# A change to a kernel

A Trainium2 kernel in raw Bass. Each change is traced through the code before it is run; then its result is given, and at the end why.

## The inputs

From the reference program:

~~~python
D_MODEL = 1024
BATCH = 1
SEQ = 1024
DEPTH = 2
DEC_BATCH = 1
DEC_SEQ = 1024
PAST_LEN = 128
N_MIXERS = 2
HEAD_DIM = 64
N_HEADS_A = 16
DILATIONS = ((128, 1), (512, 4), (2048, 16))
N_DIL = len(DILATIONS)
DIL_BLOCK_Q = 64
N_BUCKETS = 32
T5_MAX_DISTANCE = 1024
N_HEADS_B = 16
GRID_W = 64
NA_KH = 8
NA_KW = 16
NA_COL_BLOCK = 16
NA_KEY_COLS = NA_COL_BLOCK + NA_KW
N_GROUPS = 4
EXPERTS_PER_GROUP = 8
N_EXPERTS = N_GROUPS * EXPERTS_PER_GROUP
TOP_K = 2
D_EXPERT = 512
ALPHA = (2 * DEPTH) ** 0.25
BETA = (8 * DEPTH) ** -0.25
N_A_LAYERS = (DEPTH + 1) // 2
N_B_LAYERS = DEPTH // 2
LN_EPS = 1e-5
NEG_INF = -1e30
kernel_name = "hybrid_dilated_neighbourhood_hmoe_encoder"
_drawn_inputs = setup_inputs
def setup_inputs(seed: int = 0) -> dict:
    key = jax.random.key(seed)
    ks = jax.random.split(key, 17)
    f32 = jnp.float32
    def nrm(k, shape, scale):
        return jax.random.normal(k, shape, f32) * scale
    da = N_HEADS_A * HEAD_DIM
    db = N_HEADS_B * HEAD_DIM
    return {
        "x_prompt": nrm(ks[0], (BATCH, SEQ, D_MODEL), 1.0),
        "x_sample": nrm(ks[1], (DEC_BATCH, DEC_SEQ, D_MODEL), 1.0),
        "t5_table": nrm(ks[2], (N_BUCKETS, N_HEADS_A), 0.5),
        "w_qkv_a": nrm(ks[3], (N_A_LAYERS, D_MODEL, N_DIL * 3 * da), D_MODEL ** -0.5),
        "w_o_a": nrm(ks[4], (N_A_LAYERS, da, D_MODEL), BETA * da ** -0.5),
        "w_qkv_b": nrm(ks[5], (N_B_LAYERS, D_MODEL, 3 * db), D_MODEL ** -0.5),
        "w_o_b": nrm(ks[6], (N_B_LAYERS, db, D_MODEL), BETA * db ** -0.5),
        "rpb_b": nrm(ks[7], (N_B_LAYERS, N_HEADS_B, 2 * NA_KH - 1, 2 * NA_KW - 1), 0.5),
        "ln_g": 1.0 + nrm(ks[8], (DEPTH, 2, D_MODEL), 0.02),
        "ln_b": nrm(ks[9], (DEPTH, 2, D_MODEL), 0.02),
        "w_rg": nrm(ks[10], (DEPTH, D_MODEL, N_GROUPS), D_MODEL ** -0.5),
        "b_rg": nrm(ks[11], (DEPTH, N_GROUPS), 0.01),
        "w_re": nrm(ks[12], (DEPTH, D_MODEL, N_EXPERTS), D_MODEL ** -0.5),
        "b_re": nrm(ks[13], (DEPTH, N_EXPERTS), 0.01),
        "w1": nrm(ks[14], (DEPTH, N_EXPERTS, D_MODEL, D_EXPERT), D_MODEL ** -0.5),
        "w3": nrm(ks[15], (DEPTH, N_EXPERTS, D_MODEL, D_EXPERT), D_MODEL ** -0.5),
        "w2": nrm(ks[16], (DEPTH, N_EXPERTS, D_EXPERT, D_MODEL), BETA * D_EXPERT ** -0.5),
    }
def setup_inputs(seed=0):
    import zlib
    import numpy as np
    out = dict(_drawn_inputs(seed))
    spreads = {}
    factors = {'t5_table': 2.685, 'b_rg': 7.175, 'b_re': 6.652}
    for name, (base, spread) in spreads.items():
        noise = np.random.default_rng([zlib.crc32(name.encode()), seed]).standard_normal(out[name].shape)
        drawn = base * np.exp(spread * noise) if base else spread * noise
        out[name] = __import__('jax').numpy.asarray(drawn.astype(out[name].dtype))
    for name, factor in factors.items():
        out[name] = (out[name] * factor).astype(out[name].dtype)
    return out
~~~

## The kernel

This version passes the check below. Parts that the changes do not touch are left out, as marked.

~~~python
from contextlib import ExitStack, contextmanager
import math
import numpy as np
import concourse.bass as bass
from concourse import mybir
F32 = mybir.dt.float32
F32R = mybir.dt.float32r
BF16 = mybir.dt.bfloat16
I32 = mybir.dt.int32
U32 = mybir.dt.uint32
ALU = mybir.AluOpType
ACT = mybir.ActivationFunctionType
AX = mybir.AxisListType
P = 128
D = 1024
KC = D // P
# ... lines 17 to 21 left out
HALF = 512
HEADS = 16
HD = 64
# ... lines 25 to 50 left out
W13_PIECES = 8
# ... lines 52 to 131 left out
    def sem(name):
        taken.append(nc.alloc_semaphore(f"{tag}_{name}"))
        return taken[-1]
# ... lines 135 to 139 left out
def project_qkv(nc, tag, x, w, ident, classes, qT, kT, v, clear=(), bias=None, late=None):
    with ExitStack() as ctx:
        def sb(name, shape, dt=F32):
            return ctx.enter_context(nc.sbuf_tensor(f"{tag}_{name}", shape, dt))
        sem = ctx.enter_context(phase_semaphores(nc, tag))
        n_g = len(classes)
        PASSES = SEQ // HALF
        KH = KC // 2
        COLS = HALF // 2
        PRODUCTS = 7
# ... lines 150 to 162 left out
        x_hi = sb("x_hi", [P, PRODUCTS, KH, HALF], F32R)
        x_lo = sb("x_lo", [P, PRODUCTS, KH, HALF], F32R)
# ... lines 165 to 171 left out
        ps_x = ctx.enter_context(nc.psum_tensor(f"{tag}_ps_x", [P, 2, KH, P], F32))
# ... lines 173 to 276 left out
        with nc.Block() as block:
            @block.gpsimd
            def _(pool):
# ... lines 280 to 333 left out
                def norm_late_rows():
                    pool.memset(late_power[:], -0.5).then_inc(late_ready, 1)
                    pool.wait_ge(x_turned, TILES_OF_PASS)
# ... lines 337 to 355 left out
                if bias:
                    diagonal_bias()
                    pool.wait_ge(x_turned, TILES_OF_PASS)
# ... lines 359 to 363 left out
                if clear:
                    zeros = x_rows[:, 0, 0, 0:2 * P]
                    pool.wait_ge(x_turned, ALL_TILES)
# ... lines 367 to 375 left out
            def _(sp):
                def load_x(c):
# ... lines 378 to 382 left out
                    if x_before(c) is not None:
                        sp.wait_ge(x_turned, x_before(c) + 1)
# ... lines 385 to 400 left out
                def store_result(n, m, u):
# ... lines 402 to 414 left out
                    def store_parts(part, joined, done):
                        part = part[:, u, :].rearrange("c (r i) -> c r i", r=r)
                        if joined:
                            sp.dma_start(rows[HD:3 * HD], part).then_inc(done, 16)
                        else:
                            sp.dma_start(rows[0:HD], part[0:HD]).then_inc(done, 16)
                            sp.dma_start(rows[3 * HD:4 * HD], part[HD:P]).then_inc(done, 16)
# ... lines 422 to 454 left out
            def _(pe):
                def turn(c):
# ... lines 457 to 463 left out
                    for k in range(KH):
                        done = pe.transpose(ps_x[:, c % 2, k, :], x_place(c)[:, 0, bass.ts(k, P)], ident[:])
                    done.then_inc(x_turned, 1)
                def product(p):
# ... lines 468 to 473 left out
                    for u in range(2):
# ... lines 475 to 482 left out
                        for piece in range(1 if kind < 2 else 2):
                            out = bank if kind < 2 else bank[:, bass.ts(piece, COLS)]
                            for k in range(KH):
                                if kind < 2:
                                    own, all_ = bass.ts(u, P), slice(0, HALF)
                                    parts = ((w_hi[:, slot, k, own], x_hi[:, m, k, all_]),
                                             (w_hi[:, slot, k, own], x_lo[:, m, k, all_]),
                                             (w_lo[:, slot, k, own], x_hi[:, m, k, all_]))
                                else:
                                    toks = bass.ts(2 * u + piece, P)
                                    parts = ((x_hi[:, m, k, toks], w_hi[:, slot, k, :]),
                                             (x_hi[:, m, k, toks], w_lo[:, slot, k, :]),
                                             (x_lo[:, m, k, toks], w_hi[:, slot, k, :]))
# ... lines 496 to 520 left out
            def scale_of(kind):
                return HD ** -0.5 if kind == 0 else 1.0
            @block.scalar
            def _(act):
                def w_high(p):
# ... lines 526 to 536 left out
                    act.activation(w_hi[:, p % W_RING], src, ACT.Copy).then_inc(w_hi_done, 1)
                def x_high(c):
# ... lines 539 to 541 left out
                    act.wait_ge(x_turned, c + 1)
                    act.activation(x_hi[:, m, :, bass.ts(t, P)], ps_x[:, c % 2], ACT.Copy).then_inc(x_hi_done, 1)
                def begin(p, u):
# ... lines 545 to 553 left out
                    for row, col in (((0, 0), (1, 1)), ((1, 0),), ((0, 1),))[m]:
                        act.activation(result(row, col, u), ps_out[:, (2 * p + u) % BANKS, :], ACT.Copy
                                       ).then_inc(begun, 1)
                def late_sum(i):
# ... lines 558 to 562 left out
                    act.activation(late_unused, late_rows[i % LATE_RING], ACT.Copy, accum_out=late_total[:, i % 2]
# ... lines 564 to 571 left out
                def finish(p):
# ... lines 573 to 577 left out
                    for u in range(2):
# ... lines 579 to 588 left out
                        act.activation(in_class_order(r, stage[:, u, :].bitcast(F32R), True),
                                       in_class_order(r, result(seq, side, u), False), ACT.Copy, scale=scale_of(kind)
# ... lines 591 to 616 left out
            def _(dve):
                def w_sum(p):
# ... lines 619 to 627 left out
                    dve.tensor_tensor(w_whole[:], w_raw[:, raw_of(n, first_block)],
                                      w_raw[:, raw_of(n, second)], ALU.add if sign > 0 else ALU.subtract
                                      ).then_inc(w_summed, 1)
                def w_low(p):
# ... lines 632 to 635 left out
                    dve.tensor_tensor(w_lo[:, p % W_RING], whole, w_hi[:, p % W_RING].bitcast(F32), ALU.subtract
                                      ).then_inc(w_lo_done, 1)
                def x_low(c):
                    h, m, t = x_tile(c)
                    dve.wait_ge(x_hi_done, c + 1)
                    dve.tensor_tensor(x_lo[:, m, :, bass.ts(t, P)], ps_x[:, c % 2],
                                      x_hi[:, m, :, bass.ts(t, P)].bitcast(F32), ALU.subtract).then_inc(x_lo_done, 1)
                def add(out, a, b, op):
                    dve.tensor_tensor(out, a, b, op).then_inc(added, 1)
                def gather_parts(p, u):
# ... lines 646 to 650 left out
                    if m in (1, 2):
# ... lines 652 to 655 left out
                        add(result(1, 1, u), result(1, 1, u), result(row, col, u),
                            (ALU.subtract, ALU.add)[m - 1])
                        return
                    dve.wait_ge(out_done, 2 * p + u + 1)
                    if m in (4, 5):
                        if m == 5:
                            dve.wait_ge(added, adds_before(p - 1) + 2 * u + 1)
                        add(result(0, 0, u), result(0, 0, u), bank, (ALU.add, ALU.subtract)[m - 4])
# ... lines 664 to 677 left out
                    dve.sem_inc(completed, 1)
                def low_parts(p):
# ... lines 680 to 685 left out
                    for u in range(2):
# ... lines 687 to 690 left out
                        dve.scalar_tensor_tensor(
                            out=in_class_order(r, stage_lo[:, u, :].bitcast(F32R), True),
                            in0=in_class_order(r, result(row, col, u), False), scalar=scale_of(kind),
                            in1=in_class_order(r, stage[:, u, :], True), op0=ALU.mult, op1=ALU.subtract
# ... lines 695 to 788 left out
V_COLS = 2 * HD + 2
LOW = 2 * (HD + 1)
B_COLS = 3 * KEYS + 2 * KEYS + P
W_PARTS = 4
WK = KC // W_PARTS
def diagonal_tiles():
    every = slice(0, P)
    masked = REL - REACH - HD
    out = [(every, slice(0, REACH), 0, masked), (every, slice(REACH, KEYS), 0, REL),
           (every, slice(KEYS, 2 * KEYS), 0, REL - REACH),
           (every, slice(2 * KEYS, 3 * KEYS - REACH), 0, REL - REACH),
           (every, slice(3 * KEYS - REACH, 3 * KEYS), 0, masked)]
    for u in range(2):
        out.append((every, slice((3 + u) * KEYS, (4 + u) * KEYS), 1, REL - P * u))
    out.append((every, slice(5 * KEYS, 5 * KEYS + P), 2, REL))
# ... lines 804 to 811 left out
class MergeInputs:
    ROWS_OF_TILE = 2 * 25 * V_COLS // 2
    def __init__(self, ctx, nc, tag, n_g, w_o, split):
        self.sem = ctx.enter_context(phase_semaphores(nc, tag))
# ... lines 816 to 818 left out
        if split:
            self.wo_hi = ctx.enter_context(nc.sbuf_tensor(f"{tag}_wo_hi", [P, KC, D], F32R))
            self.wo_lo = ctx.enter_context(nc.sbuf_tensor(f"{tag}_wo_lo", [P, KC, D], F32R))
# ... lines 822 to 825 left out
    def part(self, i):
        return slice(WK * i, WK * i + WK)
# ... lines 828 to 841 left out
def dilated_attention(nc, ident, scratch, merge):
# ... lines 843 to 852 left out
    for t in range(SEQ_TILES):
        r, half = t % 4, t // 4
        jobs.append(dict(g=1, t=t, nk=KEYS, bias=(3 + half) * KEYS, chunk=V0[1] + 2 * r,
                         q=slice(half * HALF + r * P, half * HALF + r * P + P), k=lambda x, r=r: of_class(x, 4, r)))
# ... lines 857 to 861 left out
    with ExitStack() as ctx:
        def sb(name, shape, dt=F32):
            return ctx.enter_context(nc.sbuf_tensor(f"da_{name}", shape, dt))
        sem = ctx.enter_context(phase_semaphores(nc, "da"))
# ... lines 866 to 886 left out
        turned = sem("turned")
# ... lines 888 to 895 left out
        with nc.Block() as block:
# ... lines 897 to 901 left out
            def top_rows(g, head):
                to, of = (slice(HD * high_place(kind, head), HD * high_place(kind, head) + HD) for kind in (1, 0))
                return q_top[to, g, head, :].bitcast(F32R), q_cross[of, g, head, :]
            def v_loads(u):
                hp, s = units[u]
                own, to = bass.ts(hp, P), slice(1, 1 + P)
                v0 = scratch.v[s * N_DIL, :, own].rearrange("(c u p) n -> u p c n", u=2, p=HD)
                out = [(v_two[HD:P, s, 0:SEQ_TILES, to], v0[0]), (v_two[0:HD, s, 1:SEQ_TILES + 1, to], v0[1])]
# ... lines 910 to 963 left out
            def _(pool):
                for i, (pad, value) in enumerate((
                        (k_parts[:, 0, :, 0:REACH], 0.0), (k_parts[:, 0, :, REACH + SEQ:K_PAD], 0.0),
                        (v_two[0:HD, :, 0, :], 0.0), (v_two[HD:P, :, SEQ_TILES, :], 0.0),
# ... lines 968 to 983 left out
            def _(pe):
# ... lines 985 to 1001 left out
                def transposes(j):
# ... lines 1003 to 1007 left out
                    for head in range(2):
                        for c in range(nc_):
                            done = pe.transpose(ps_t[:, j % 2, head * nc_ + c, :],
                                                prob[:, j % 2, head, bass.ts(c, P)], ident[:])
                    done.then_inc(turned, 1)
                def outputs(j):
# ... lines 1014 to 1020 left out
                    for head in range(2):
                        own = slice((HD + 1) * head, (HD + 1) * head + HD + 1)
                        for c in range(nc_):
                            for side in range(2):
                                rows_of = bass.ts(side, HD)
                                done = pe.matmul(ps_o[rows_of, j % 2, own], probT[:, j % 4, head * nc_ + c, rows_of],
                                                 v_two[:, u % 2, job["chunk"] + c, own], start=(c == 0),
                                                 stop=(c == nc_ - 1), tile_position=(0, HD * side))
# ... lines 1029 to 1042 left out
            def _(dve):
                dve.memset(q_top[HD:P, :, 0, :], 0.0).then_inc(q_zeroed, 1)
                dve.memset(q_top[0:HD, :, 1, :], 0.0).then_inc(q_zeroed, 1)
                def add_bias(j):
# ... lines 1047 to 1055 left out
                    dve.sem_inc(stepped, 1)
# ... lines 1057 to 1073 left out
            def _(act):
# ... lines 1075 to 1078 left out
                def exps(j):
                    u, n, job = work[j]
                    for head in range(2):
                        act.wait_ge(biased, 2 * j + head + 1)
                        if head == 0 and j >= 2:
                            act.wait_ge(turned, j - 1)
# ... lines 1085 to 1087 left out
                def copy(j):
                    u, n, job = work[j]
                    act.wait_ge(turned, j + 1)
# ... lines 1091 to 1093 left out
                    act.activation(probT[:, j % 4, 0:m, :], ps_t[:, j % 2, 0:m, :], ACT.Copy
# ... lines 1095 to 1109 left out
def merge_and_norm(nc, tag, inputs, x, gain, shift, w_rg, b_rg, w_re, b_re, ident, logits, scratch):
# ... lines 1111 to 1117 left out
    with ExitStack() as ctx:
        def sb(name, shape, dt=F32):
            return ctx.enter_context(nc.sbuf_tensor(f"{tag}_{name}", shape, dt))
        def ps(name, shape):
            return ctx.enter_context(nc.psum_tensor(f"{tag}_{name}", shape, F32))
        sem = inputs.sem
        if inputs.split:
            wo_hi, wo_lo = inputs.wo_hi, inputs.wo_lo
        else:
            wo_hi = sb("wo_hi", [P, KC, D], F32R)
            wo_lo = sb("wo_lo", [P, KC, D], F32R)
        wr = sb("wr", [P, KC, P])
# ... lines 1130 to 1139 left out
        oT_hi = sb("oT_hi", [P, 2, KC, P], F32R)
        oT_lo = sb("oT_lo", [P, 2, KC, P], F32R)
# ... lines 1142 to 1149 left out
        x1T = sb("x1T", [P, KC, P])
        ps_o = ps("ps_o", [P, 2, 4, P])
        ps_x = ps("ps_x", [P, 2, 4, P])
        ps_h = ps("ps_h", [P, H_BANKS, HALF])
        ps_l = ps("ps_l", [P, P])
# ... lines 1155 to 1174 left out
        def spread(w):
            return by_pair(w).unsqueeze(3).to_broadcast([P, PAIRS, 2, HD])
        with nc.Block() as block:
# ... lines 1178 to 1205 left out
            def _(pe):
                def turn_o(t):
                    pe.wait_ge(merges, t + 1)
                    for h in range(2):
                        if t:
                            pe.wait_ge(o_lo, 2 * (t - 1) + h + 1)
                        for k in range(4):
                            done = pe.transpose(ps_o[:, h, k, :], merged[:, t % 2, bass.ts(4 * h + k, P)], ident[:])
                        done.then_inc(o_turned, 1)
                def project(t, h):
# ... lines 1216 to 1219 left out
                    for k in range(KC):
# ... lines 1221 to 1228 left out
                        for m, (stationary, moving) in enumerate(parts):
                            done = pe.matmul(ps_h[:, bank, :], stationary, moving, start=(k == 0 and m == 0),
                                             stop=(k == KC - 1 and m == 2))
                    done.then_inc(projected, 1)
                def turn_x(t):
                    pe.wait_ge(x1_done, t + 1)
                    for h in range(2):
                        if t:
                            pe.wait_ge(x1T_done, 2 * (t - 1) + h + 1)
                        for k in range(4):
                            done = pe.transpose(ps_x[:, h, k, :], x1[:, t % 2, bass.ts(4 * h + k, P)], ident[:])
                        done.then_inc(x1_turned, 1)
                def route(t):
# ... lines 1242 to 1246 left out
                    for k in range(KC):
                        done = pe.matmul(ps_l[:], x1T[:, k, :], wr[:, k, :], start=(k == 0), stop=(k == KC - 1))
# ... lines 1249 to 1263 left out
            def _(act):
# ... lines 1265 to 1268 left out
                def scale(t):
                    if n_g > 1 and t >= ACT_FROM:
                        act.wait_ge(weighted, t + 1)
                        for g in (0, 2):
                            for head in range(HEADS):
                                rows = heads(t % 2, g)[:, head // 2, head % 2, :]
                                done = act.activation(rows, rows, ACT.Copy, scale=weight[:, g, head:head + 1])
                        done.then_inc(scaled, 1)
                def hi(t):
                    for h in range(2):
# ... lines 1279 to 1281 left out
                        act.activation(oT_hi[:, t % 2, 4 * h:4 * h + 4, :], ps_o[:, h], ACT.Copy).then_inc(o_hi, 1)
                def copy_x(t):
                    for h in range(2):
# ... lines 1285 to 1287 left out
                        act.activation(x1T[:, 4 * h:4 * h + 4, :], ps_x[:, h], ACT.Copy).then_inc(x1T_done, 1)
# ... lines 1289 to 1292 left out
                def split_high(i):
                    if not inputs.split:
                        ks = inputs.part(i)
                        act.wait_ge(w_loaded[i], 16)
                        act.activation(wo_hi[:, ks, :], w_raw[:, ks, :], ACT.Copy).then_inc(wo_hi_done, 1)
# ... lines 1298 to 1324 left out
            def _(pool):
                pool.memset(power[:], -0.5).then_inc(ready, 1)
                pool.memset(wr[:], 0.0).then_inc(padded, 1)
                for n, i in enumerate(BY_POOL if not inputs.split else ()):
                    ks = inputs.part(i)
                    pool.wait_ge(wo_hi_done, n + 1)
                    pool.tensor_tensor(wo_lo[:, ks, :], w_raw[:, ks, :], wo_hi[:, ks, :].bitcast(F32), ALU.subtract
# ... lines 1332 to 1337 left out
            def _(dve):
# ... lines 1339 to 1343 left out
                def weigh_first(t):
# ... lines 1345 to 1357 left out
                    dve.tensor_tensor(by_branch(gap[:]), by_pair(low[:]).unsqueeze(1).to_broadcast([P, n_g, PAIRS, 2]),
                                      stat(u, 0), ALU.subtract).then_inc(gapped, 1)
# ... lines 1360 to 1388 left out
                def lo(t):
                    for h in range(2):
                        dve.wait_ge(o_hi, 2 * t + h + 1)
                        at = (slice(None), t % 2, slice(4 * h, 4 * h + 4))
                        dve.tensor_tensor(oT_lo[at], ps_o[:, h], oT_hi[at].bitcast(F32), ALU.subtract
# ... lines 1394 to 1403 left out
                def measure(t):
# ... lines 1405 to 1409 left out
                    dve.sem_inc(stepped, 1)
# ... lines 1411 to 1414 left out
                def centre(t):
# ... lines 1416 to 1423 left out
                    dve.scalar_tensor_tensor(out=centred[:], in0=res[:], scalar=mean_var[:, u, 0:1], in1=gain_sb[:],
                                             op0=ALU.subtract, op1=ALU.mult).then_inc(gained, 1)
# ... lines 1426 to 1443 left out
                def split_low(i):
                    if not inputs.split:
                        ks = inputs.part(i)
                        dve.wait_ge(wo_hi_done, len(BY_POOL) + i + 1)
                        dve.tensor_tensor(wo_lo[:, ks, :], w_raw[:, ks, :], wo_hi[:, ks, :].bitcast(F32), ALU.subtract
# ... lines 1449 to 1479 left out
class Routing:
    def __init__(self, ctx, nc, tag):
        def sb(name, shape, dt=F32):
            return ctx.enter_context(nc.sbuf_tensor(f"{tag}_{name}", shape, dt))
# ... lines 1484 to 1488 left out
class ExpertWeights:
    def __init__(self, ctx, nc, tag, w1, w3, w2):
        sem = ctx.enter_context(phase_semaphores(nc, f"{tag}_raw"))
        self.w1, self.w3, self.w2 = w1, w3, w2
        self.w13_raw = ctx.enter_context(nc.sbuf_tensor(f"{tag}_w13_raw", [P, 2 * W13_PIECES, D], F32))
        self.w2_raw = ctx.enter_context(nc.sbuf_tensor(f"{tag}_w2_raw", [P, W2_PIECES, D], F32))
        self.w_hi = ctx.enter_context(nc.sbuf_tensor(f"{tag}_w_hi", [P, W13_PIECES, D], F32R))
        self.w13_loaded = [sem(f"w13_loaded{i}") for i in range(W13_PIECES // 2)]
        self.w2_loaded = [sem(f"w2_loaded{i}") for i in range(W2_PIECES // 2)]
    def load_w13(self, eng, e, side, i):
        w = (self.w1, self.w3)[i // 2][bass.ds(e, 1), (i % 2) * HALF:(i % 2 + 1) * HALF, :]
        at = side * W13_PIECES + 2 * i
# ... lines 1501 to 1503 left out
    def split_first(self, act, pieces):
        for p in pieces:
            if p % 2 == 0:
                act.wait_ge(self.w13_loaded[p // 2], 32)
            act.activation(self.w_hi[:, p, :], self.w13_raw[:, p, :], ACT.Copy)
# ... lines 1509 to 1511 left out
def route_tokens(nc, tag, routing, weights, const, scratch):
    with ExitStack() as ctx:
        def sb(name, shape, dt=F32):
            return ctx.enter_context(nc.sbuf_tensor(f"{tag}_{name}", shape, dt))
        sem = ctx.enter_context(phase_semaphores(nc, tag))
# ... lines 1517 to 1546 left out
        change, used, new, count, fetch, ahead, after, pack = (sb(n, [1, B]) for n in (
            "change", "used", "new", "count", "fetch", "ahead", "after", "pack"))
# ... lines 1549 to 1573 left out
        with nc.Block() as block:
            @block.sync
            def _(sp):
                loaded = weights.w13_loaded
                for i in range(len(loaded)):
                    sp.sem_inc(loaded[i], 16)
# ... lines 1580 to 1584 left out
            def _(pe):
# ... lines 1586 to 1592 left out
                for i in range(2):
                    done = pe.matmul(ps_expert[:, i], passed_by[:, i:i + 1], const.ident[:, 0:B], start=True, stop=True)
# ... lines 1595 to 1611 left out
            def _(act):
# ... lines 1613 to 1616 left out
                weights.split_first(act, range(W13_PIECES - 2))
                act.wait_ge(expert_turned, 1)
                act.activation(expert_side[:], ps_expert[:], ACT.Copy).then_inc(expert_copied, 1)
                weights.split_first(act, range(W13_PIECES - 2, W13_PIECES))
                act.wait_ge(blocks_marked, 1)
                for t in range(T):
                    act.activation(token_at[:, t], at_block[:, t], ACT.Copy, scale=token[:, t:t + 1]
                                   ).then_inc(tokens_marked, 1)
            @block.gpsimd
            def _(pool):
# ... lines 1627 to 1638 left out
                link(pool.tensor_tensor(change[:, 1:B], expert_side[:, 0, 1:B], expert_side[:, 0, 0:B - 1], ALU.subtract))
# ... lines 1640 to 1657 left out
                pool.wait_ge(weights.w13_loaded[W13_PIECES // 2 - 1], 32)
# ... lines 1659 to 1661 left out
            def _(dve):
# ... lines 1663 to 1678 left out
                dve.tensor_tensor(g_shift[:], g_log, wide(o["g_max"], G), ALU.subtract).then_inc(shifted, 1)
# ... lines 1680 to 1688 left out
                dve.tensor_tensor(o["gap"], o["max2"], o["max1"], ALU.subtract).then_inc(shifted, 1)
# ... lines 1690 to 1703 left out
                tt(starts[:], ends[:], n_rows[:], ALU.subtract)
# ... lines 1705 to 1730 left out
                link(dve.tensor_scalar(o["both"], o["gap_exp"], 1.0, None, ALU.add))
# ... lines 1732 to 1735 left out
                tt(gates_lo[:], gates[:], gates_hi[:].bitcast(F32), ALU.subtract)
# ... lines 1737 to 1757 left out
def closing_programs(sem, space, gain, shift, out, scratch, tiles):
# ... lines 1759 to 1807 left out
    def close_gpsimd(pool):
        pool.sem_inc(rested, 1)
# ... lines 1810 to 1825 left out
    def close_scalar(act):
        def add_up(t):
# ... lines 1828 to 1832 left out
            act.activation(unused[:, 0], rows[:, t % RING], ACT.Copy, accum_out=total[:, t % 2]).then_inc(summed, 1)
# ... lines 1834 to 1885 left out
def experts(nc, tag, routing, weights, ident, scratch, gain, shift, out, tiles):
    with ExitStack() as ctx:
        def sb(name, shape, dt=F32):
            return ctx.enter_context(nc.sbuf_tensor(f"{tag}_{name}", shape, dt))
        def ps(name, shape):
            return ctx.enter_context(nc.psum_tensor(f"{tag}_{name}", shape, F32))
        sem = ctx.enter_context(phase_semaphores(nc, tag))
        FC = D_EXPERT // P
        CHUNK = 11
        W13_LOADS = W13_PIECES // 2
        DVE_LOWS = 6
        POOL_LOWS = W13_PIECES - DVE_LOWS
        W2_LOADS = W2_PIECES // 2
        w13_raw, w2_raw = weights.w13_raw, weights.w2_raw
        w_hi = weights.w_hi
        w2_high = sb("w2_high", [P, W2_PIECES, D], F32R)
        w_lo = sb("w_lo", [P, EXPERT_PIECES, D], F32R)
        x_row = sb("x_row", [P, D])
        column = sb("column", [P, 1], U32)
        y_column = sb("y_column", [P, 1], U32)
        share = sb("share", [P, 1])
        sb("x_shift", [P, 104])
        xT_hi = sb("xT_hi", [P, KC, P], F32R)
        xT_lo = sb("xT_lo", [P, KC, P], F32R)
        gate = sb("gate", [P, D_EXPERT])
# ... lines 1911 to 1925 stand in the diff
        w13_hi = sem("w13_hi")
        dve_lo = sem("dve_lo")
        pool_lo = sem("pool_lo")
        pool_first = sem("pool_first")
        w13_used = sem("w13_used")
        w2_hi = sem("w2_hi")
        w2_lo = sem("w2_lo")
        w2_used = sem("w2_used")
        gated = sem("gated")
        hidden_done = sem("hidden_done")
        h_turned = sem("h_turned")
        h_hi = sem("h_hi")
        h_lo = sem("h_lo")
# ... lines 1939 to 1967 left out
        with nc.Block() as block:
# ... lines 1969 to 1982 left out
                    next_w13(b, at.count)
                over_blocks(sp, body)
                for i in range(W13_LOADS):
                    sp.wait_ge(w13_loaded[i], 16 * N_EXPERTS + 16)
                close_sync(sp)
            @block.tensor
            def _(pe):
                pe.sem_inc(x_turned, 2)
                pe.sem_inc(w13_used, W13_PIECES)
                pe.sem_inc(w2_used, W2_PIECES)
                pe.sem_inc(h_turned, 1)
                def turn_x(b):
                    pe.wait_ge(x_loaded, 16 * b + 16)
# ... lines 1996 to 2003 stand in the diff
                    m_hi, m_lo = moving
                    pe.matmul(out, hi, m_hi, start=k_first, stop=False)
                    pe.matmul(out, hi, m_lo, start=False, stop=False)
                    return pe.matmul(out, lo, m_hi, start=False, stop=k_last)
                def up(b, n):
                    pe.wait_ge(x_lo, 2 * b + 2)
                    pe.wait_ge(hidden_done, b + 1)
                    for p in range(W13_PIECES):
                        low, each, first_piece = low_of(p)
                        pe.wait_ge(low, each * (n + 1) + p - first_piece + 1)
                        out = (ps_gate, ps_up)[p // 4]
                        for j in range(2):
                            k = 2 * (p % 4) + j
                            cols = bass.ts(j, D_EXPERT)
                            done = products(out[:], (xT_hi[:, k, :], xT_lo[:, k, :]),
                                            (w_hi[:, p, cols], w_lo[:, p, cols]), k == 0, k == KC - 1)
                        done.then_inc(w13_used, 1)
                def down(b, n):
                    pe.wait_ge(h_lo, b + 1)
                    pe.wait_ge(y_done, 2 * b + 2)
                    for k in range(FC):
                        pe.wait_ge(w2_lo, W2_PIECES * (n + 1) + k + 1)
                        p = W13_PIECES + k
# ... lines 2027 to 2031 left out
                def turn_h(b):
# ... lines 2033 to 2035 left out
                    for k in range(FC):
                        done = pe.transpose(ps_h[:, k, :], gate[:, bass.ts(k, P)], ident[:])
# ... lines 2038 to 2048 left out
                pe.sem_inc(freed, 1)
                last = used_blocks(pe) - 1
                down(last, Block(pe, last).count)
            def split_w13(eng, b, n, side, pieces, part):
                for p in pieces:
                    at = side * W13_PIECES + p
                    raw = w13_raw[:, p, :] if first(b) else w13_raw[:, bass.ds(at, 1), :].rearrange("p a n -> p (a n)")
                    if part == "hi":
                        if p % 2 == 0:
                            eng.wait_ge(w13_loaded[p // 2], 16 * n + 16)
                        eng.wait_ge(w13_used, W13_PIECES * b + p + 1)
                        eng.activation(w_hi[:, p, :], raw, ACT.Copy).then_inc(w13_hi, 1)
                    else:
                        eng.wait_ge(w13_hi, W13_PIECES * n + p + 1)
                        eng.tensor_tensor(w_lo[:, p, :], raw, w_hi[:, p, :].bitcast(F32), ALU.subtract
                                          ).then_inc(low_of(p)[0], 1)
            @block.scalar
            def _(act):
                act.sem_inc(w13_hi, 2 * W13_PIECES)
                act.sem_inc(w2_hi, W2_PIECES)
                def split_next(b, at, pieces):
                    with act.If(at.next_new > 0):
                        split_w13(act, b + 1, at.count + at.next_new, at.next_side, pieces, "hi")
                def silu(b):
                    act.wait_ge(w13_used, W13_PIECES * b + W13_PIECES + 4)
                    act.wait_ge(h_turned, b + 1)
                    act.activation(gate[:], ps_gate[:], ACT.Silu).then_inc(gated, 1)
                def x_parts(b):
# ... lines 2077 to 2083 stand in the diff
                            act.wait_ge(w2_loaded[k // 2], 16 * n)
                        act.wait_ge(w2_used, W2_PIECES * b + k + 1)
                        act.activation(w2_high[:, k, :], w2_raw[:, k, :], ACT.Copy).then_inc(w2_hi, 1)
                def h_parts(b):
                    act.wait_ge(h_turned, b + 2)
                    act.wait_ge(w2_used, W2_PIECES * b + W2_PIECES)
                    act.activation(hT_hi[:], ps_h[:], ACT.Copy).then_inc(h_hi, 1)
                def block_of(b, at):
                    split_next(b, at, range(4))
                    silu(b)
                    split_next(b, at, range(4, 8))
                    x_parts(b + 1)
                    with act.If(at.new > 0):
# ... lines 2097 to 2101 left out
                    h_parts(b - 1)
                    block_of(b, at)
                over_blocks(act, body)
                h_parts(used_blocks(act) - 1)
                close_scalar(act)
            @block.vector
            def _(dve):
                dve.sem_inc(y_done, 2)
                dve.sem_inc(dve_lo, 2 * DVE_LOWS)
                dve.sem_inc(w2_lo, 2 * W2_PIECES)
                dve.sem_inc(hidden_done, 1)
                def multiply(b):
                    dve.wait_ge(gated, b + 1)
                    dve.wait_ge(w13_used, W13_PIECES * b + 2 * W13_PIECES)
                    dve.tensor_tensor(gate[:], gate[:], ps_up[:], ALU.mult).then_inc(hidden_done, 1)
# ... lines 2117 to 2125 stand in the diff
                    dve.wait_ge(shared, b + 1)
                    dve.wait_ge(y_stored, 16 * b + 16)
                    dve.wait_ge(w2_used, W2_PIECES * b + 2 * W2_PIECES)
                    for h in range(2):
                        dve.tensor_scalar(y[:, bass.ts(h, HALF)], ps_y[:, h, :], share[:], None, ALU.mult
                                          ).then_inc(y_done, 1)
                def h_parts(b):
                    dve.wait_ge(h_hi, b + 1)
                    dve.tensor_tensor(hT_lo[:], ps_h[:], hT_hi[:].bitcast(F32), ALU.subtract).then_inc(h_lo, 1)
                def split_w2(b, n):
                    for k in range(W2_PIECES):
                        p = W13_PIECES + k
                        dve.wait_ge(w2_hi, W2_PIECES * n + k + 1)
                        dve.tensor_tensor(w_lo[:, p, :], w2_raw[:, k, :], w2_high[:, k, :].bitcast(F32), ALU.subtract
# ... lines 2140 to 2153 left out
                for p in range(DVE_LOWS, W13_PIECES):
                    dve.tensor_tensor(w_lo[:, p, :], w13_raw[:, p, :], w_hi[:, p, :].bitcast(F32), ALU.subtract
# ... lines 2156 to 2166 left out
            def _(pool):
                pool.sem_inc(pool_lo, 2 * POOL_LOWS)
                def gather_x(b):
                    if first(b):
                        pool.indirect_dma_start(out=x_row[:], out_offset=None, in_=scratch.x1,
                                                in_offset=bass.IndirectOffsetOnAxis(ap=routing.tokens[:, 0:1], axis=0)
                                                ).then_inc(x_loaded, 16)
                        pool.sem_inc(picked, 1)
                        return
                    pool.wait_ge(x_turned, 2 * b + 2)
# ... lines 2177 to 2179 left out
                    pool.sem_inc(stepped, 1)
                    pool.indirect_dma_start(out=x_row[:], out_offset=None, in_=scratch.x1,
# ... lines 2182 to 2188 left out
                def add_y_two_before(b):
# ... lines 2190 to 2192 left out
                    pool.sem_inc(stepped, 1)
# ... lines 2194 to 2196 left out
                def rest(b, at):
                    with pool.If(at.next_new > 0):
                        split_w13(pool, b + 1, at.count + at.next_new, at.next_side, range(DVE_LOWS, W13_PIECES), "lo")
# ... lines 2200 to 2205 left out
                pool.sem_inc(y_picked, 1)
# ... lines 2207 to 2212 left out
                for i in range(POOL_LOWS):
                    pool.wait_ge(pool_first, i + 1)
                    pool.sem_inc(pool_lo, 1)
# ... lines 2216 to 2223 left out
                pool.sem_inc(stepped, 1)
# ... lines 2225 to 2227 left out
def grid_attention(nc, ident, scratch, merge):
# ... lines 2229 to 2241 left out
    with ExitStack() as ctx:
        def sb(name, shape, dt=F32):
            return ctx.enter_context(nc.sbuf_tensor(f"ga_{name}", shape, dt))
        sem = ctx.enter_context(phase_semaphores(nc, "ga"))
# ... lines 2246 to 2265 left out
        turned = sem("turned")
# ... lines 2267 to 2273 left out
        with nc.Block() as block:
            def qk_loads(u):
# ... lines 2276 to 2278 left out
                for head in range(2):
                    keep = slice(HD * high_place(1, head), HD * high_place(1, head) + HD)
# ... lines 2281 to 2310 left out
            def _(pool):
# ... lines 2312 to 2314 left out
                for i in range(W_PARTS):
                    ks = merge.part(i)
                    pool.wait_ge(merge.w_loaded[i], 16)
                    pool.tensor_copy(merge.wo_hi[:, ks, :], merge.raw(i)).then_inc(merge.hi_done, 1)
                    pool.wait_ge(merge.hi_done, i + 1)
                    pool.tensor_tensor(merge.wo_lo[:, ks, :], merge.raw(i), merge.wo_hi[:, ks, :].bitcast(F32),
                                       ALU.subtract).then_inc(merge.lo_done, 1)
            @block.tensor
            def _(pe):
# ... lines 2324 to 2339 left out
                def transposes(j):
# ... lines 2341 to 2344 left out
                    for part, chunks in enumerate((range(3), range(3, n))):
                        if j >= 1:
                            pe.wait_ge(turned_sb, 2 * (j - 1) + part + 1)
                        for c in chunks:
                            done = pe.transpose(ps_t[:, part, c - chunks[0], :], prob[:, j % 2, bass.ts(c, P)],
                                                ident[:])
                        done.then_inc(turned, 1)
                def outputs(j):
# ... lines 2353 to 2358 left out
                    own = slice((HD + 1) * head, (HD + 1) * head + HD + 1)
                    for c in range(n):
                        for side in range(2):
                            rows_of = bass.ts(side, HD)
                            done = pe.matmul(ps_o[rows_of, j % 2, own], probT[:, j % 2, c, rows_of],
                                             v_two[:, u % 2, c0 + c, own], start=(c == 0), stop=(c == n - 1),
                                             tile_position=(0, HD * side))
# ... lines 2366 to 2376 left out
            def _(dve):
                dve.memset(q_top[HD:P, :, 0, :], 0.0).then_inc(q_zeroed, 1)
                dve.memset(q_top[0:HD, :, 1, :], 0.0).then_inc(q_zeroed, 1)
                def add_bias(j):
# ... lines 2381 to 2390 left out
                    dve.sem_inc(stepped, 1)
# ... lines 2392 to 2397 left out
                def place(j):
                    u, i, head, c0, n, col, keys_of = work[j]
                    dve.wait_ge(summed, j + 1)
                    own = slice((HD + 1) * head, (HD + 1) * head + HD + 1)
# ... lines 2402 to 2409 left out
            def _(act):
# ... lines 2411 to 2415 left out
                def exps(j):
                    u, i, head, c0, n, col, keys_of = work[j]
                    act.wait_ge(biased, j + 1)
                    if j >= 2:
                        act.wait_ge(turned, 2 * (j - 2) + 2)
                    act.activation(prob[:, j % 2, 0:keys_of], minus_s[:, j % 3, 0:keys_of], ACT.Exp,
                                   bias=rows[:, u % 2, i, LOW + head:LOW + head + 1], scale=-1.0).then_inc(exped, 1)
                def copy(j):
# ... lines 2424 to 2426 left out
                    for part, chunks in enumerate((range(3), range(3, n))):
                        act.wait_ge(turned, 2 * j + part + 1)
                        act.activation(probT[:, j % 2, chunks[0]:chunks[-1] + 1, :],
                                       ps_t[:, part, 0:len(chunks), :], ACT.Copy).then_inc(turned_sb, 1)
# ... lines 2431 to 2440 left out
class Constants:
    def __init__(self, ctx, nc, ident):
        def sb(name, shape, dt=F32):
            return ctx.enter_context(nc.sbuf_tensor(f"const_{name}", shape, dt))
        self.ident = ident
# ... lines 2446 to 2453 left out
def load_constants(nc, const, c_ident, c_iota, c_token, c_less, c_first_row, c_turns):
    loaded, filled = nc.alloc_semaphore("const_loaded"), nc.alloc_semaphore("const_filled")
    with nc.Block() as block:
        @block.sync
        def _(sp):
            sp.dma_start(const.raw[:], c_less).then_inc(loaded, 16)
            sp.dma_start(const.ident[:], c_ident).then_inc(loaded, 16)
# ... lines 2461 to 2466 left out
        def _(act):
            act.wait_ge(loaded, 96)
            act.activation(const.less[:], const.raw[:], ACT.Copy)
            act.activation(const.ones[:], const.ident[:], ACT.Copy, scale=0.0, bias=1.0)
# ... lines 2471 to 2473 left out
def build(nc, a, y):
    scratch = Scratch(nc)
    with nc.sbuf_tensor("ident", [P, P], F32) as ident, ExitStack() as kept:
        const = Constants(kept, nc, ident)
        load_constants(nc, const, a["c_ident"], a["c_iota"], a["c_token"], a["c_less"], a["c_first_row"],
                       a["c_turns"])
        def attend_and_finish(tag, layer, n_g, attention, x, w_o, out, tiles=range(TILES)):
            with ExitStack() as ctx:
                routing = Routing(ctx, nc, tag)
                with ExitStack() as held:
                    inputs = MergeInputs(held, nc, f"{tag}_in", n_g, w_o, n_g == 1)
                    attention(nc, ident, scratch, inputs)
                    merge_and_norm(nc, f"{tag}_mn", inputs, x, a["ln_g"][layer, 0], a["ln_b"][layer, 0],
                                   a["w_rg"][layer], a["b_rg"][layer], a["w_re"][layer], a["b_re"][layer],
                                   ident, routing.logits, scratch)
                with ExitStack() as held:
                    weights = ExpertWeights(held, nc, f"{tag}_ex", a["w1"][layer], a["w3"][layer], a["w2"][layer])
                    route_tokens(nc, f"{tag}_rt", routing, weights, const, scratch)
                    experts(nc, f"{tag}_ex", routing, weights, ident, scratch, a["ln_g"][layer, 1], a["ln_b"][layer, 1],
                            out, tiles)
        bias = BiasWork(scratch, a["rpb_b"][0], a["c_edge"], a["c_inner"], a["t5_table"], a["c_bucket"])
        project_qkv(nc, "qa", a["x"], a["w_qkv_a"][0], ident, TOKEN_CLASSES, scratch.qT, scratch.kT, scratch.v,
# ... lines 2496 to 2498 left out
        project_qkv(nc, "qb", scratch.x2, a["w_qkv_b"][0], ident, (1,), scratch.qT, scratch.kT, scratch.v,
# ... lines 2500 to 2517 left out
~~~

## The check

Each version is built for the chip and then run in the instruction-level simulator with its race detector on. The run must end, and the outputs must be finite and agree with the reference within bounds. A version can fail by a data race, a semaphore race, a deadlock, NaN or inf, wrong values, a read of memory that it has not written, or a refusal by the build. The simulator fills memory that was never written with NaN and refuses most reads of bytes that still belong to an earlier tile.

## Change 1, to the kernel above

~~~diff
--- before.py
+++ after.py
@@ -1911,15 +1911,18 @@
         hT_hi = sb("hT_hi", [P, FC, P], F32R)
         hT_lo = sb("hT_lo", [P, FC, P], F32R)
         y = sb("y", [P, D])
-        ps_x = ps("ps_x", [P, 2, 4, P])
+        ps_x = ps("ps_x", [P, 2, KC, HD])
         ps_gate = ps("ps_gate", [P, D_EXPERT])
         ps_up = ps("ps_up", [P, D_EXPERT])
         ps_h = ps("ps_h", [P, FC, P])
         ps_y = ps("ps_y", [P, 2, HALF])
+        def by_half(turned):
+            return turned.rearrange("p k (r n) -> p r k n", r=2)
         w13_loaded, w2_loaded = weights.w13_loaded, weights.w2_loaded
         picked = sem("picked")
         stepped = sem("stepped")
         x_loaded = sem("x_loaded")
+        x_turning = sem("x_turning")
         x_turned = sem("x_turned")
         x_hi = sem("x_hi")
         x_lo = sem("x_lo")
@@ -1996,8 +1999,12 @@
                     for h in range(2):
                         if not first(b):
                             pe.wait_ge(x_lo, 2 * b + h - 1)
+                        pe.sem_inc(x_turning, 1)
                         for k in range(4):
-                            done = pe.transpose(ps_x[:, h, k, :], x_row[:, bass.ts(4 * h + k, P)], ident[:])
+                            for r in range(2):
+                                toks = bass.ts(r, HD)
+                                done = pe.transpose(ps_x[:, r, 4 * h + k, :], x_row[toks, bass.ts(4 * h + k, P)],
+                                                    ident[toks, toks], tile_position=(HD * r, 0))
                         done.then_inc(x_turned, 1)
                 def products(out, stationary, moving, k_first, k_last):
                     hi, lo = stationary
@@ -2077,7 +2084,8 @@
                     for h in range(2):
                         act.wait_ge(x_turned, 2 * b + h + 3)
                         act.wait_ge(w13_used, W13_PIECES * b + W13_PIECES)
-                        act.activation(xT_hi[:, 4 * h:4 * h + 4, :], ps_x[:, h], ACT.Copy).then_inc(x_hi, 1)
+                        ks = slice(4 * h, 4 * h + 4)
+                        act.activation(by_half(xT_hi[:, ks, :]), ps_x[:, :, ks, :], ACT.Copy).then_inc(x_hi, 1)
                 def split_w2(b, n):
                     for k in range(W2_PIECES):
                         if k % 2 == 0:
@@ -2117,9 +2125,9 @@
                 def x_parts(b):
                     for h in range(2):
                         dve.wait_ge(x_hi, 2 * b + h + 1)
-                        at = (slice(None), slice(4 * h, 4 * h + 4))
-                        dve.tensor_tensor(xT_lo[at], ps_x[:, h], xT_hi[at].bitcast(F32), ALU.subtract
-                                          ).then_inc(x_lo, 1)
+                        ks = slice(4 * h, 4 * h + 4)
+                        dve.tensor_tensor(by_half(xT_lo[:, ks, :]), ps_x[:, :, ks, :],
+                                          by_half(xT_hi[:, ks, :].bitcast(F32)), ALU.subtract).then_inc(x_lo, 1)
                 def outputs(b):
                     dve.wait_ge(y_done, 2 * b + 2)
                     dve.tensor_copy(share[:], routing.shares[:, bass.ds(b, 1)]).then_inc(shared, 1)
~~~

### Trace

1. The diff, hunk by hunk.
- Hunk 1: `ps_x` goes from `[P, 2, 4, P]` to `[P, 2, KC, HD]`. It adds the view `by_half` and the semaphore `x_turning`.
- Hunk 2: PE `turn_x` gains `pe.sem_inc(x_turning, 1)` per half h. Each 128×128 transpose becomes two of 64 tokens, writing `ps_x[:, r, 4 * h + k, :]` with `tile_position=(HD * r, 0)`.
- Hunk 3: ACT `x_parts` copies `ps_x[:, :, ks, :]` into `by_half(xT_hi[:, ks, :])`.
- Hunk 4: DVE `x_parts` reads `ps_x[:, :, ks, :]` and `by_half(xT_hi)`, and writes `by_half(xT_lo)`.

2. Space and banks. The old tile held 2×4×128×4 = 4096 bytes per partition. The new one holds 2×8×64×4 = 4096 bytes. The PSUM total stays at 2+1+1+1+2 = 7 banks, given FC = 4.
- Old: index h chose a run of 2048 bytes, so half h lived in one bank (call them A and B).
- New: index r chooses the 2048-byte run. `ps_x[:, r, kk, :]` lies at r×2048 + kk×256.
- h=0 occupies bytes 0–1023 of A and of B. h=1 occupies bytes 1024–2047 of A and of B.
- All outputs span partitions 0–127, so all four quadrants are involved.
Both halves now share both banks.

3. Legality of the new transposes. The input `x_row[toks, bass.ts(4 * h + k, P)]` is 64 partitions × 128 and starts at partition 0 or 64. `ident[toks, toks]` is a 64×64 identity starting at the same partition. The output is 128 partitions × 64 fp32 starting at partition 0. The Trainium skill, TensorE: Matmul & The Clock Gate, requires the tile row to equal the operands' start partition and the tile column to equal the output's. Here `(0, 0)` and `(64, 0)` match. Each output is 256 bytes inside one bank.

4. Do two row tiles meet in one bank? Row tile 0 (r=0) always writes bank A. Row tile 64 (r=1) always writes bank B. The index `r` in second place of `ps_x[:, r, 4 * h + k, :]` keeps them apart, so that collision is closed.

5. Values and views. For r=1, kk=5 the output is out[f, n] = x_row[64+n, 640+f]. `by_half` of a `[P, 4, 128]` slice gives `[P, 2, 4, 64]` with steps 64, 128, 1, so element (r, k, n) is column r×64+n of chunk k. The source `ps_x[:, :, ks, :]` is `[P, 2, 4, 64]` with steps 512, 64, 1. Token 64+n lands in column 64+n as before. Partitions come from dim 0 only, there are three free dims, and the DVE instruction has one PSUM input. Every byte read for half h is written by the eight transposes of h. The placement is correct.

6. The new semaphore. `x_turning` rises by 2 per block, and no printed line waits on it. It sits between `pe.wait_ge(x_lo, 2 * b + h - 1)` and the transposes, and the wait stays ahead of them. `done.then_inc(x_turned, 1)` still hangs on the last transpose, now (k=3, r=1). Matmuls complete in program order, so that increment covers all eight. No wait was removed. The body of `phase_semaphores`, which may clear the semaphore, is left out.

7. Counts. `x_turned` starts at 2 and half h of block b raises it to 2b+h+3. `x_hi` and `x_lo` reach 2b+h+1 after half h of block b.
- ACT waits `x_turned >= 2 * b + h + 3`.
- DVE waits `x_hi >= 2 * b + h + 1`.
- PE waits `x_lo >= 2 * b + h - 1`, which is the DVE read of the same half h of block b−1.
These counts protect the byte ranges of each half. The question is whether they also protect banks.

8. First trip, b=0. `first(b)` skips the `x_lo` wait.
- PE writes h=0 and `x_turned` becomes 3.
- PE goes on to h=1 with no wait and writes bytes 1024–2047 of A and B.
- ACT h=0 needs `x_turned >= 3` and `w13_used >= 8`. The second is met by `pe.sem_inc(w13_used, W13_PIECES)`.
- ACT then reads bytes 0–1023 of A and B.
Nothing makes ACT h=0 wait for `x_turned >= 4`, and nothing makes PE h=1 wait for `x_hi >= 1`. The call site of `x_parts(0)` is left out, so the steady state is traced next.

9. Middle trip, b=5.
- PE h=0 waits `x_lo >= 9` and PE h=1 waits `x_lo >= 10`. Both counts belong to block 4.
- ACT h=0 waits `x_turned >= 13`, raised by PE h=0, and `w13_used >= 48`, the end of `up(4)`.
- `up(4)` opens with `pe.wait_ge(x_lo, 2 * b + 2)`, which is 10.
The order of `up(4)` and `turn_x(5)` on PE is left out. If `turn_x(5)` follows `up(4)`, ACT h=0 is released by 13 while PE writes h=1 in the same banks. If it precedes `up(4)`, the wait for 48 would cover the PE writes. This pair therefore depends on unseen lines.

10. ACT against DVE, which needs no unseen order. At b=5:
- ACT h=0 raises `x_hi` to 11.
- DVE h=0 waits `x_hi >= 11` and reads bytes 0–1023 of A and B.
- ACT h=1 waits only on `x_turned >= 14` and `w13_used >= 48`, then reads bytes 1024–2047 of A and B.
`w13_used >= 48` comes from `up(4)`, which knows `x_lo` only up to 10, while DVE h=0 raises it to 11. No printed line stands between the two ACT trips that waits on `x_lo`. The two reads are released together by the end of ACT h=0. In the old layout they fell on different banks. The same holds for b=0 (`x_hi` = 1) and for the last block.

11. Is a same-bank pair at different bytes a fault? The Trainium skill, PSUM — Partial Sum Buffer, states that two different engines on one bank and quadrant at once raise a collision. That includes a ScalarE read against a VectorE read, and disjoint columns. It says to guard by bank rather than by address. Steps 8 to 10 are such pairs.

12. Remaining places. `up(b)` waits `x_lo >= 2b+2` before reading `xT_hi` and `xT_lo`, and those counts are unchanged. The wait graph gained no edge, so no new deadlock cycle forms.

13. Weighing. A build refusal of the 64-row transposes or the four-dimensional views is possible and would come first, but step 3 and step 5 found no broken rule. The unordered ACT h=1 and DVE h=0 reads of banks A and B exist on every block. The PE write of h=1 against the ACT read of h=0 is likely on the first block already. The forecast is a PSUM bank conflict reported as a data race. A small chance of passing remains if the detector tracks bytes rather than banks.

Verdict before the run: it fails with a data race (chance of passing: 12 in 100).

### Result

The version failed with a data race.

~~~text
PsumBankConflict: PSUM bank conflict (core 0): Activation READ(a_ex_ps_x) and the earlier PE WRITE(a_ex_ps_x) both use PSUM bank 0, partitions 0-31, and nothing orders them: the earlier instruction is PE instruction #14902 and engine Activation is only synchronized with PE instructions through #14895.
Prior Instruction I-35478 :  PE Matmult out=[dt.float32@a_ex_ps_x_set+448:[[1024, 128], [1, 64]]] in=[dt.float32@ident_set:[[128, 64], [1, 64]], dt.float32@a_ex_x_row_set+896:[[1024, 64], [1, 128]]] start_tensor_calc=True stop_tensor_calc=True is_transpose=True tile_size=(64, 128) tile_position=(0, 0) 
Current Instruction I-36510 : ACT Activation wait:S[a_ex_w13_used]>=8 out=[dt.float32r@a_ex_xT_hi_set:[[1024, 128], [64, 2], [128, 4], [1, 64]]] in=[dt.float32@a_ex_ps_x_set:[[1024, 128], [512, 2], [1, 256]], 0, 1, 0] func=ActivationFunctionType.Copy  update:S[a_ex_x_hi]++1
~~~

## Trying a fix

Step 8 found this: offset 448 is r=0, chunk 7 of h=1, written by PE #14902, while Activation's h=0 read is synchronized only through #14895. Step 10's reads and step 9's PE h=0 write need bank ordering too: each stage must await both halves.

~~~diff
--- before.py
+++ after.py
@@ -1999,5 +1999,5 @@
                     for h in range(2):
                         if not first(b):
-                            pe.wait_ge(x_lo, 2 * b + h - 1)
+                            pe.wait_ge(x_lo, 2 * b)
                         pe.sem_inc(x_turning, 1)
                         for k in range(4):
@@ -2083,5 +2083,5 @@
                 def x_parts(b):
                     for h in range(2):
-                        act.wait_ge(x_turned, 2 * b + h + 3)
+                        act.wait_ge(x_turned, 2 * b + 4)
                         act.wait_ge(w13_used, W13_PIECES * b + W13_PIECES)
                         ks = slice(4 * h, 4 * h + 4)
@@ -2125,5 +2125,5 @@
                 def x_parts(b):
                     for h in range(2):
-                        dve.wait_ge(x_hi, 2 * b + h + 1)
+                        dve.wait_ge(x_hi, 2 * b + 2)
                         ks = slice(4 * h, 4 * h + 4)
                         dve.tensor_tensor(by_half(xT_lo[:, ks, :]), ps_x[:, :, ks, :],
~~~

PE now finishes both halves before ACT reads, ACT finishes before DVE reads, and DVE finishes before the next block is turned, so no two engines share a `ps_x` bank. Each new count is the one that h=1 already waited for, and no printed wait makes the awaited h=1 work wait for the h=0 work now held back, so no cycle should form. Space is unchanged. The remaining risk is a fault hidden so far, in the row-tiled transposes, the views or unseen lines. Chance of passing: 88 in 100.

The patched version passed the check.

The run confirms that the patched version passes the check; it was not run on a chip. The patch cures the fault and gives up overlaps, among them PE h=1 with ACT h=0 and ACT h=1 with DVE h=0. No run tested a hunk alone. `pe.wait_ge(x_lo, 2 * b)` may repeat the order from `up(b - 1)` if `turn_x(b)` follows it, which left-out lines decide.

## Why change 1 failed

The rule that decides the case is in the message and in the Trainium skill, PSUM — Partial Sum Buffer: two engines on one bank and quadrant at the same time collide even at disjoint columns, giving an error and wrong reads. Before the change, `ps_x[:, h]` gave each half its own 2048-byte bank, so the waits per half also kept the banks apart. On a chip the read could return wrong data whenever the two overlap (not run).

The trace in hindsight. Steps 2 and 8 decided it, and both hold.

Step 13 gave the ACT–DVE pair of step 10 first, as present on every block, and called the PE–ACT pair likely. The message names PE–ACT at b=0. No run shows the ACT–DVE pair alone, since the patched version orders both pairs at once.

Steps 6, 8 and 9 noted left-out lines: `phase_semaphores`, the call of `x_parts(0)`, the order of `up(4)` and `turn_x(5)`. The message settles the second: nothing unseen ordered ACT after h=1. It also shows that the build accepts the 64-row transposes and the views, and that the detector tracks banks. The pass bears out the placement of step 5.

The trace did not examine the next block's h=0 transposes against the h=1 reads. Step 9 gives their count, `x_lo >= 9`, which leaves out both the ACT read and the DVE read of h=1. If `turn_x(5)` follows `up(4)`, the wait for 10 that opens `up(4)` already orders the transposes after both reads.

To carry over. When a change reorders the indices of a PSUM tile, recompute which bank each producer and consumer slice lies in. Then check that the existing waits order every pair of engines per bank and quadrant, not only per byte range.
